# A change to a kernel

A Trainium2 kernel in raw Bass. Each change is traced through the code before it is run; then its result is given, and at the end why.

## The inputs

From the reference program:

~~~python
D_MODEL = 1024
BATCH = 1
SEQ = 512
DEPTH = 2
POOL_GROUPS = 4
POOL_WINDOWS = (2, 4, 8, 16)
POOL_WIDTH = 3 * D_MODEL // 8
POOL_GROUP_DIM = POOL_WIDTH // POOL_GROUPS
CONV_WIDTH = 3 * D_MODEL // 8
HEAD_DIM = 64
DIL_CONFIGS = ((128, 1), (512, 4), (2048, 16))
HEADS_PER_GROUP = 4
ATTN_HEADS = HEADS_PER_GROUP * len(DIL_CONFIGS)
ATTN_WIDTH = ATTN_HEADS * HEAD_DIM
ATTN_OUT_WIDTH = HEADS_PER_GROUP * HEAD_DIM
ROT_DIM = HEAD_DIM // 4
ROPE_THETA = 500000.0
QUERY_BLOCK = 128
N_BRANCHES = 3
IN_SPLITS = (POOL_WIDTH, CONV_WIDTH, CONV_WIDTH, CONV_WIDTH, ATTN_WIDTH, ATTN_WIDTH, ATTN_WIDTH, N_BRANCHES * D_MODEL)
IN_WIDTH = POOL_WIDTH + 3 * CONV_WIDTH + 3 * ATTN_WIDTH + N_BRANCHES * D_MODEL
MEM_LEN = 256
MEM_HEADS = 4
MEM_HEAD_DIM = D_MODEL // 8
MEM_WIDTH = MEM_HEADS * MEM_HEAD_DIM
D_FF = ((8 * D_MODEL // 3 + 127) // 128) * 128
CONV_K = 3
RMS_EPS = 1e-6
GRID_W = 64
CTX_LEN = 256
ROPE_THETA_2 = 10000.0
NORM_EPS = 1e-6
NEG_INF = -1e30
C_V = 64
def setup_inputs(seed=0):
    out = dict(first_inputs(seed))
    for name, value in second_inputs(seed + 1).items():
        if name != "x":
            out[name + "_2"] = value
    return out
def setup_inputs(seed=0):
    import zlib
    import numpy as np
    out = dict(_drawn_inputs(seed))
    spreads = {}
    factors = {'ada_b_2': 5.683,
     'norm_g_2': 3.206,
     'ab_sink_2': 64.0,
     'diff_lambda_2': 8.0,
     'diff_subln_g_2': 8.0,
     'mla_q_norm_g_2': 8.0,
     'mla_kv_norm_g_2': 7.593}
    for name, (base, spread) in spreads.items():
        noise = np.random.default_rng([zlib.crc32(name.encode()), seed]).standard_normal(out[name].shape)
        drawn = base * np.exp(spread * noise) if base else spread * noise
        out[name] = jnp.asarray(drawn.astype(out[name].dtype))
    for name, factor in factors.items():
        out[name] = (out[name] * factor).astype(out[name].dtype)
    return out
~~~

## The kernel

This version passes the check below. Parts that the changes do not touch are left out, as marked.

~~~python
from contextlib import ExitStack
import numpy as np
import concourse.bass as bass
from concourse import mybir
ALU = mybir.AluOpType
ACT = mybir.ActivationFunctionType
F32 = mybir.dt.float32
F32R = mybir.dt.float32r
BF16 = mybir.dt.bfloat16
I32 = mybir.dt.int32
AX_X = mybir.AxisListType.X
P = 128
D = 1024
KT = D // P
SEQ = 512
CTX = 256
TC = SEQ + CTX
DEPTH = 2
FF = 2816
FT = FF // P
FF_PARTS = ((0, 8), (8, 8), (16, 6))
POOL_W = (2, 4, 8, 16)
PG = 96
CW = 384
CT = CW // P
HD = 64
AW = 768
Q1 = 4 * CW
K1 = Q1 + AW
# ... lines 30 to 35 stand in the diff
C_HEADS, C_QL, C_KVL, C_ROPE = 16, 384, 256, 32
AC = 256
MH = 4
# ... lines 39 to 49 left out
class Counts:
    def __init__(self):
        self.here, self.outer = {}, {}
    def start(self, sem, value, view=""):
        self.here[(sem.name, view)] = value
    def next(self, sem, k=1, view=""):
        key = (sem.name, view)
# ... lines 57 to 65 stand in the diff
def two_blocks(nc, A, out):
    with ExitStack() as ctx:
        low = 16512
        high = 229368
        class Region:
            def __init__(self, at, end):
                self.at, self.end = at, end
            def __call__(self, name, shape, dt=F32):
                n = int(np.prod(shape[1:])) * (2 if dt == BF16 else 4)
                t = nc.alloc_sbuf_tensor_at(name, shape, dt, offset=self.at)
                self.at += -(-n // 32) * 32
                assert self.at <= self.end, (name, self.at, self.end)
# ... lines 78 to 86 stand in the diff
        rope_c = keep("rope_c", [P, SEQ])
        rope_s = keep("rope_s", [P, SEQ])
        perm = keep("perm", [P, P])
        ones = keep("ones", [P, P])
        ident = keep("ident", [P, P])
# ... lines 92 to 99 left out
        hh = keep("hh", [P, KT, TC], F32R)
        hl = keep("hl", [P, KT, TC], F32R)
# ... lines 102 to 112 left out
        bih = z("bih", [P, 9, SEQ], F32R)
# ... lines 114 to 123 left out
        mgh = z("mgh", [P, KT, SEQ], F32R)
        mgl = z("mgl", [P, KT, SEQ], F32R)
# ... lines 126 to 128 left out
        poh = z("poh", [P, 4, SEQ], F32R)
        pol = z("pol", [P, 4, SEQ], F32R)
# ... lines 131 to 140 left out
        ofh = z("ofh", [P, 4, SEQ], F32R)
        ofl = z("ofl", [P, 4, SEQ], F32R)
# ... lines 143 to 184 left out
        o3h = z("o3h", [P, KT, SEQ], F32R)
        o3l = z("o3l", [P, KT, SEQ], F32R)
# ... lines 187 to 190 left out
        acc = [ctx.enter_context(nc.psum_tensor(f"acc{i}", [P, 2, 512], F32)) for i in range(2)]
        pt = ctx.enter_context(nc.psum_tensor("pt", [P, 2, 512], F32))
        ob = [ctx.enter_context(nc.psum_tensor(f"ob{i}", [P, 512], F32)) for i in range(2)]
# ... lines 194 to 209 left out
        def sem(name):
            return ctx.enter_context(nc.semaphore(name))
        loaded = sem("loaded")
        mask_in = sem("mask_in")
        ctx_in = sem("ctx_in")
# ... lines 215 to 221 stand in the diff
        acc_free = [sem(f"acc_free{i}") for i in range(2)]
        pt_free = sem("pt_free")
# ... lines 224 to 233 left out
        h_ready = sem("h_ready")
# ... lines 235 to 246 left out
        merged_ready = sem("merged_ready")
        conv_ready = sem("conv_ready")
        silu_ready = sem("silu_ready")
        act_ready = sem("act_ready")
# ... lines 251 to 259 left out
        feat_done, feat_hi, feat_ready = sem("feat_done"), sem("feat_hi"), sem("feat_ready")
# ... lines 261 to 268 left out
        pe_past, dve_past = sem("pe_past"), sem("dve_past")
        def past(e, s):
            e.sem_inc(s, 1)
# ... lines 272 to 274 left out
            return ap.rearrange("p (b n) -> p b n", b=nb(T)[0])
# ... lines 276 to 300 stand in the diff
        def mm3(e, o, wh, wl, xh, xl, first, last):
# ... lines 302 to 319 stand in the diff
        K8 = [(k, k, P) for k in range(KT)]
# ... lines 321 to 323 left out
        def give(e, sems):
            for s in sems:
                e.sem_inc(s, 1)
        def pe_stats(e, c, T):
            b, n = nb(T)
            e.wait_ge(pt_free, c.next(pt_free))
            for k in range(KT):
                e.wait_ge(sq_ready, c.next(sq_ready))
                for i in range(b):
                    mm = e.matmul(pt[:, i, 0:n], ones[:, :], sq[:, k % 2, i * n:i * n + n],
                                  start=k == 0, stop=k == KT - 1)
                mm.then_inc(sq_used, 1)
        def act_rstd(e, c, T, scale=1.0):
# ... lines 337 to 357 left out
        def dve_apply(e, c, src, hi, lo, tiles, segs):
            e.wait_ge(rstd_ready, c.next(rstd_ready))
            tiles = list(tiles)
# ... lines 361 to 365 left out
            for k in tiles:
                if k + 1 in tiles:
                    if k > tiles[0]:
                        e.wait_ge(h_ready, c.next(h_ready, len(segs)))
                    scaled(k + 1)
                for a, b, _, B in segs:
                    e.wait_ge(h_hi, c.next(h_hi))
                    if B is None:
                        e.tensor_tensor(lo[:, k, a:b], t2[:, k % 2, a:b], hi[:, k, a:b].bitcast(F32),
                                        ALU.subtract).then_inc(h_ready, 1)
                    else:
                        e.scalar_tensor_tensor(out=lo[:, k, a:b], in0=t2[:, k % 2, a:b], scalar=B(k),
                                               in1=hi[:, k, a:b].bitcast(F32), op0=ALU.add,
                                               op1=ALU.subtract).then_inc(h_ready, 1)
# ... lines 380 to 397 stand in the diff
            if last:
                e.memset(ysum[:, 0:T], 0.0).then_inc(dve_step, 1)
                e.wait_ge(dve_step, c.next(dve_step))
                past(e, dve_past)
            def body(e, i):
                for j in range(2):
                    if unit:
                        dve_unit(e, c, 0, j)
                    s = c.turn("slab")
                    ym = y[:, bass.ds(2 * i + j, 1), :].rearrange("p o (b n) -> p (o b) n", b=nb(T)[0])
                    e.wait_ge(slab_done, c.next(slab_done))
                    if first:
                        e.tensor_scalar(ym, p3(acc[s], T), 1.0, None, ALU.mult).then_inc(dve_step, 1)
                    else:
                        e.tensor_tensor(ym, p3(acc[s], T), ym, ALU.add).then_inc(dve_step, 1)
                    e.wait_ge(dve_step, c.next(dve_step))
                    e.sem_inc(acc_free[s], 1)
                    if last:
                        e.tensor_tensor(v3(sq[:, j, 0:T], T), ym, ym, ALU.mult).then_inc(dve_step, 1)
                        e.wait_ge(dve_step, c.next(dve_step))
                        e.tensor_tensor(ysum[:, 0:T], ysum[:, 0:T], sq[:, j, 0:T], ALU.add).then_inc(dve_step, 1)
                        e.wait_ge(dve_step, c.next(dve_step))
                if unit:
                    dve_unit_out(e, c, 0, unit[0], i + unit[1])
# ... lines 422 to 424 left out
        def pe_postnorm(e, c, T):
# ... lines 426 to 428 left out
            for i in range(b):
                mm = e.matmul(pt[:, i, 0:n], ones[:, :], ysum[:, i * n:i * n + n], start=True, stop=True)
# ... lines 431 to 449 left out
        def pe_tiles(e, c, tiles, kts, xh, xl, fresh=0, tail_w=None):
            take(e, c, acc_free + [pt_free] + ob_free)
            def post(j):
# ... lines 453 to 456 left out
                if t["kind"] == "rope":
                    M = t["M"]
# ... lines 459 to 468 left out
            for j in range(len(tiles) + 1):
                if j < len(tiles):
                    t = tiles[j]
                    slab(e, c, t["T"], t.get("xh", xh), t.get("xl", xl), t.get("kts", kts), M=t["M"],
                         fresh=fresh if j == 0 else 0, free=False, c0=t.get("c0", 0))
# ... lines 474 to 480 left out
            e.wait_ge(tile_ready, c.next(tile_ready, len(tiles) - out))
# ... lines 482 to 492 stand in the diff
                    t = tiles[j - 1]
                    T, M = t["T"], t["M"]
                    e.wait_ge(slab_done, done if j == N else done - 1)
                    if j >= 3:
                        e.wait_ge(tile_ready, c.next(tile_ready))
                    e.activation(v3(t2raw(j - 1)[0:M, 0:T], T), p3(acc[bank[j - 1]], T, M), ACT.Copy)\
                     .then_inc(raw_ready, 1)
                if j >= 2 and tiles[j - 2]["kind"] != "v":
                    t = tiles[j - 2]
                    e.wait_ge(sum_ready, c.next(sum_ready))
                    e.activation(t["hi"], t.get("arrange", same)(t2[0:t["R"], j % 2, 0:t["T"]]), ACT.Copy)\
                     .then_inc(tile_hi, 1)
            c.next(tile_ready, min(2, N))
# ... lines 506 to 522 left out
        def dve_sum(e, c, t, j):
            T, M = t["T"], t["M"]
# ... lines 525 to 550 left out
        def pe_attention(e, c, its):
            N = len(its)
            take(e, c, acc_free + [pt_free])
            for n in range(N + 2):
                if n < N:
                    t = its[n]
                    S = acc[n % 2][:, :, :].rearrange("p b n -> p (b n)")
# ... lines 558 to 582 left out
        def act_attention(e, c, its):
            N = len(its)
            for n in range(N + 2):
                if n < N:
# ... lines 587 to 590 left out
                    S = acc[s][:, :, :].rearrange("p b n -> p (b n)")[:, c0:c0 + w]
# ... lines 592 to 640 left out
        def pe_diff(e, c, its):
            N = len(its)
            take(e, c, acc_free + [pt_free])
            for n in range(N + 2):
                def scores(m):
                    if n:
                        e.wait_ge(map_ready, c.next(map_ready))
                    for q_hi, q_lo, k_hi, k_lo, c0 in its[n]["maps"][m]:
                        S = acc[m][:, :, :].rearrange("p b n -> p (b n)")
# ... lines 650 to 672 left out
        def act_diff(e, c, its):
            N = len(its)
            for n in range(N + 1):
                def exps(m):
# ... lines 677 to 681 left out
                    S = acc[m][:, :, :].rearrange("p b n -> p (b n)")[:, c0:c0 + w]
# ... lines 683 to 694 left out
        def dve_diff(e, c, its):
# ... lines 696 to 698 left out
            for n in range(N + 2):
                def maxima(m):
                    t, k = its[n], 2 * (n % 2) + m
                    S = acc[m][:, :, :].rearrange("p b n -> p (b n)")[:, t["c0"]:t["c0"] + len(t["v"]) * P]
# ... lines 703 to 735 left out
        def pe_features(e, c, src, nf, nt, normed=KT):
            take(e, c, [pt_free])
            for f in range(nf):
                if f >= normed:
                    e.wait_ge(heads_normed, c.next(heads_normed, nt))
                if f >= (2 if nt == 4 else 1):
                    e.wait_ge(feat_ready, c.next(feat_ready))
                for r in range(nt):
# ... lines 744 to 751 stand in the diff
                src = pt[:, f % 2, :] if nt == 4 else pt[:, :, 0:384]
                dst = hi[:, f, :] if nt == 4 else v3(hi[:, f, :], TC)
                e.activation(arrange(dst), (lambda a: a.rearrange("p (r i) -> p r i", r=4))(src) if arrange is not same else src,
                             ACT.Copy).then_inc(feat_hi, 1)
        def dve_features(e, c, hi, lo, nf, nt, arrange=same, normed=KT):
            for f in range(nf):
# ... lines 758 to 763 left out
                src = pt[:, f % 2, :] if nt == 4 else pt[:, :, 0:384]
                if arrange is not same:
                    src = src.rearrange("p (r i) -> p r i", r=4)
# ... lines 767 to 772 stand in the diff
                w = A["ada_w_2"][bass.ds(l, 1), h * 512:h * 512 + 512, bass.ds(u * AC, AC)]
                e.dma_start(adaw[:, 4 * h:4 * h + 4, :], w.rearrange("o (k p) m -> p (o k) m", p=P)).then_inc(ada_in[h], 16)
        def dve_unit(e, c, b, half=None):
            for k in range(KT) if half is None else range(4 * half, 4 * half + 4):
# ... lines 777 to 790 left out
        def pe_unit(e, c, b):
            e.wait_ge(ada_sums, c.next(ada_sums))
            past(e, pe_past)
            for j in range(AC // P):
                for s in range(2):
                    mm = e.matmul(ob[b][:, 2 * j + s:2 * j + s + 1], adap[:, b, s, j * P:j * P + P], edge[:, 4, 0:1],
                                  start=True, stop=True)
            mm.then_inc(ada_done, 1)
        def dve_unit_out(e, c, b, l, u):
# ... lines 800 to 804 left out
            past(e, dve_past)
        def unit_of(part, down):
            before = sum(n // 2 for _, n in FF_PARTS[:part + down]) + KT // 2 * part
            return 1 + before
# ... lines 809 to 831 stand in the diff
            for p, (_, n) in enumerate(FF_PARTS):
                def up(e, i):
                    if conv:
# ... lines 835 to 841 stand in the diff
                                if conv:
                                    e.activation(zf[:, j, PAD:], acc[s][:, 0, :], ACT.Copy).then_inc(act_step, 1)
# ... lines 844 to 846 left out
                                else:
                                    e.activation(v3(sq[:, j, 0:T], T), p3(acc[s], T), ACT.Silu).then_inc(act_step, 1)
# ... lines 849 to 853 left out
                        if conv:
                            e.wait_ge(conv_ready, c.next(conv_ready))
                            e.activation(sq[:, j, 0:T], t2[:, j, 0:T], ACT.Silu).then_inc(silu_ready, 1)
                turns(e, c, n // 2, up)
                def down(e, i):
# ... lines 859 to 873 stand in the diff
                e.memset(zf[:, :, 0:PAD], 0.0).then_inc(dve_step, 1)
                e.wait_ge(dve_step, c.next(dve_step))
                past(e, dve_past)
            for p, (u0, n) in enumerate(FF_PARTS):
# ... lines 878 to 918 left out
                def body(e, i):
                    for j in range(2):
                        u = (2 * i + j + u0) * P
                        load(e, c, [(0, P, rows_of(up, l, 0, KT, u))])
                        load(e, c, [(0, P, rows_of(up, l, 0, KT, u + FF))])
                turns(e, c, n // 2, body)
                sp_cols(e, c, down, l, n, u0 * P)
        def sp_cols(e, c, W, l, kt, k0=0):
            def body(e, i):
                for j in range(2):
                    load(e, c, [(0, P, rows_of(W, l, k0, kt, (2 * i + j) * P))])
# ... lines 930 to 932 left out
        def _(sp):
# ... lines 934 to 953 left out
            def layer(e, l):
# ... lines 955 to 968 left out
                def gates(e, m):
                    for br in range(3):
                        load(e, c, [(0, P, rows_of(w_in, l, 0, KT, m * P + (G1 + br * D)))])
                    load(e, c, [(0, PG, rows_of(A["w_branch_a"], l, 0, 4, m * P, rows=PG)),
                                (4, P, rows_of(A["w_branch_b"], l, 0, 3, m * P)),
                                (7, P, rows_of(A["w_branch_c"], l, 0, 2, m * P))])
# ... lines 975 to 983 left out
            ab = A["ab_w_in_2"]
# ... lines 985 to 991 left out
            sp.dma_start(sink[:, :], A["ab_sink_2"][0].partition_broadcast(P)).then_inc(mask_in, 16)
# ... lines 993 to 1003 stand in the diff
            sp_cols(sp, c, A["ab_w_out_2"], 0, KT)
            sp_ffn(sp, c, 0, A["ffn_w13_2"], A["ffn_w2_2"])
            w = A["mla_w_in_2"]
            for j in range(2):
                load(sp, c, [(0, P, rows_of(w, 0, 0, KT, j * P))])
# ... lines 1009 to 1014 left out
            def heads_c(e, i):
                for j in range(MH):
                    load(e, c, [(0, P, rows_of(A["mla_wq_b_2"], 0, 0, 3, (MH * i + j) * PG, PG))], PG)
                    load(e, c, [(0, P, rows_of(A["mla_wkv_b_2"], 0, 0, 2, (MH * i + j) * P))])
# ... lines 1019 to 1023 left out
                sp.dma_start(out[0, r * P:r * P + P, :], outb[:, r, :]).then_inc(stored, 16)
            sp.wait_ge(stored, 64)
# ... lines 1026 to 1066 stand in the diff
            def qk(hi, lo, g):
                return dict(kind="rope", M=P, R=P, T=SEQ, hi=by_res_view(hi[:, g, :]), lo=by_res_view(lo[:, g, :]),
                            arrange=by_residue)
            tok = [slice(r, SEQ, RES) for r in range(RES)]
            return ([qk(qh, ql, g) for g in range(3)] + [qk(kh, kl, g) for g in range(3)]
                    + [dict(kind="v", M=P, T=SEQ, n=P, r0=0, tok=tok, v=vt[:, g, :, :]) for g in range(3)])
# ... lines 1073 to 1086 left out
        def tiles_mem():
            ctx_cols = [slice(i * P, i * P + P) for i in range(2)]
            return ([dict(kind="plain", M=P, R=P, T=CTX, hi=kmh[:, a, :], lo=kml[:, a, :]) for a in range(4)]
                    + [dict(kind="v", M=P, T=CTX, n=P, r0=0, tok=ctx_cols, v=vm[:, a, :, :]) for a in range(4)]
                    + [dict(kind="plain", M=P, R=P, T=SEQ, hi=qmh[:, a, :], lo=qml[:, a, :]) for a in range(4)])
# ... lines 1092 to 1096 left out
        def tile_kg():
            return [dict(kind="rope", M=P, R=P, T=TC, hi=kgh[:, :], lo=kgl[:, :]),
                    dict(kind="v", M=P, T=TC, n=P, r0=0, tok=all_tok, v=vg[:, :, :])]
        def tiles_ab():
            return [dict(kind="rope", M=P, R=P, T=TC, hi=qgh[:, :], lo=qgl[:, :]),
                    dict(kind="rope", M=P, R=P, T=TC, hi=qdh[:, :], lo=qdl[:, :]),
                    dict(kind="rope", M=P, R=P, T=TC, hi=kdh[:, :], lo=kdl[:, :]),
                    dict(kind="v", M=P, T=TC, n=P, r0=0, tok=all_tok, v=vd[:, :, :])]
# ... lines 1105 to 1118 left out
        def its_diff(t):
            def keys(m, r):
                rs, cs = slice(m * HD, m * HD + HD), slice(r * P, r * P + P)
                parts = [(0, SEQ), (SEQ, TC)] if r < 4 else [(SEQ, TC)]
                return [(qdh[rs, cs], qdl[rs, cs], kdh[rs, a:b], kdl[rs, a:b], a) for a, b in parts]
            return [dict(maps=[keys(m, r) for m in range(2)], v=[vd[:, i, :] for i in range(0 if r < 4 else 4, 6)],
                         c0=0 if r < 4 else SEQ, scale=HD ** -0.5, dst=ot2[:, r, bass.ds(t * P + 512, P)])
                    for r in range(6)]
        def tile_kr():
            return [dict(kind="rope", M=PG, R=PG, T=TC, hi=kch[0:PG, 0, :], lo=kcl[0:PG, 0, :])]
        def tiles_c():
            out_ = []
            for j in range(MH):
                out_ += [dict(kind="rope", M=PG, R=PG, T=SEQ, hi=qch[0:PG, j, :], lo=qcl[0:PG, j, :],
                              kts=[(k, k, P) for k in range(3)]),
                         dict(kind="kv", M=P, R=HD, T=TC, n=HD, r0=HD, tok=all_tok, v=vc[:, j, :, :],
                              hi=kch[0:HD, j, :], lo=kcl[0:HD, j, :], kts=[(k, 3 + k, P) for k in range(2)])]
            return out_
# ... lines 1137 to 1142 left out
        K9 = [[(k, k, PG) for k in range(4)], [(k, k, P) for k in range(4, 7)], [(k, k, P) for k in range(7, 9)]]
        @block.tensor
        def _(pe):
            c = Counts()
            give(pe, acc_free + [pt_free] + ob_free)
# ... lines 1148 to 1154 stand in the diff
                    if k >= 2:
                        e.wait_ge(lt_out, c.next(lt_out))
                    for r in range(n):
                        tr = e.transpose(acc[k % 2][:, 0, r * P:r * P + P], src[:, r, k * P:k * P + P], ident[:, :])
# ... lines 1159 to 1163 left out
            for t, n in enumerate(PAR_ROWS):
# ... lines 1165 to 1167 left out
                pe.transpose(acc[t % 2][0:w, 0, 0:n], prow[0:n, t, 0:w], ident[0:n, 0:n]).then_inc(lt_done, 1)
# ... lines 1169 to 1179 left out
            give(pe, acc_free)
            def layer(e, l):
                pe_stats(e, c, TC)
                for g in range(4):
# ... lines 1184 to 1230 stand in the diff
                pe_postnorm(e, c, SEQ)
            turns(pe, c, DEPTH, layer)
            pe.wait_ge(cin_in, 16 * DEPTH)
# ... lines 1234 to 1236 left out
            pe_tiles(pe, c, tile_kg(), K8, hh, hl, fresh=2)
            def heads_ab(e, t):
                pe_tiles(e, c, tiles_ab(), K8, hh, hl)
                pe_attention(e, c, its_ab(t))
# ... lines 1241 to 1247 stand in the diff
            pe_postnorm(pe, c, TC)
            pe_stats(pe, c, TC)
            for j in range(5):
                slab(pe, c, SEQ if j < 3 else TC, hh, hl, K8, fresh=2 if j == 0 else 0)
# ... lines 1252 to 1258 stand in the diff
                pe_tiles(e, c, tiles_c(), None, lath, latl)
# ... lines 1260 to 1266 stand in the diff
            pe_postnorm(pe, c, SEQ)
            take(pe, c, acc_free)
            pe.wait_ge(x_ready, KT * (1 + 3 * DEPTH + 2 * DEPTH))
# ... lines 1270 to 1276 left out
        def _(act):
# ... lines 1278 to 1288 left out
            act.wait_ge(set_done, 2 + len(PAR_ROWS))
# ... lines 1290 to 1300 stand in the diff
                        e.wait_ge(pool_ready, c.next(pool_ready))
                    e.activation(ub[0:PG, g % 2, PAD:], acc[s][0:PG, 0, :], ACT.Copy).then_inc(act_step, 1)
# ... lines 1303 to 1305 left out
                    e.wait_ge(sum_ready, c.next(sum_ready))
# ... lines 1307 to 1313 stand in the diff
                        e.wait_ge(bi_ready, c.next(bi_ready))
                    e.activation(bxs[:, i % 2, :], acc[s][:, 0, :], ACT.Copy).then_inc(act_step, 1)
# ... lines 1316 to 1359 stand in the diff
                act_ffn(e, c, SEQ, True, l=l)
                act_postnorm(e, c, SEQ)
            turns(act, c, DEPTH, layer)
# ... lines 1363 to 1404 stand in the diff
            c = Counts()
            for s in (slab_done, tr_done, pv_done):
                c.start(s, 2)
            def turned(e, col0, n, signal):
                for k in range(KT):
                    e.wait_ge(lt_done, c.next(lt_done))
                    e.tensor_copy(xres[:, k, col0:col0 + n * P], acc[k % 2][:, 0, 0:n * P]).then_inc(signal, 1)
            dve.memset(small[:, 63:64], EPS).then_inc(dve_step, 1)
            dve.wait_ge(dve_step, c.next(dve_step))
            for t, n in enumerate(PAR_ROWS):
                w = PG if t == 5 else P
                dve.wait_ge(lt_done, c.next(lt_done))
                dve.tensor_copy(par[0:w, t, 0:n], acc[t % 2][0:w, 0, 0:n]).then_inc(set_done, 1)
# ... lines 1418 to 1438 left out
            def layer(e, l):
# ... lines 1440 to 1515 left out
                def gates(e, m):
                    c.turn("slab"), c.turn("slab"), c.turn("slab")
                    s = c.turn("slab")
                    c.next(slab_done, 3)
                    e.wait_ge(slab_done, c.next(slab_done))
                    e.wait_ge(gate_ready, c.next(gate_ready, 3))
                    for b, o in enumerate((acc[s][:, 0, :], acc[s][:, 1, :], pt[:, 0, :])):
                        e.tensor_tensor(PROD[b], o, GATE[b], ALU.mult).then_inc(dve_step, 1)
                    e.wait_ge(dve_step, c.next(dve_step, 3))
                    e.sem_inc(acc_free[s], 1)
                    e.sem_inc(pt_free, 1)
                    e.sem_inc(gates_used, 1)
                    for b in (1, 2):
                        e.tensor_tensor(PROD[0], PROD[0], PROD[b], ALU.add).then_inc(dve_step, 1)
                        e.wait_ge(dve_step, c.next(dve_step))
                    m_h = mgh[:, bass.ds(m, 1), :].rearrange("p o n -> p (o n)")
                    m_l = mgl[:, bass.ds(m, 1), :].rearrange("p o n -> p (o n)")
                    e.tensor_scalar(m_h, PROD[0], 1.0, None, ALU.mult).then_inc(dve_step, 1)
                    e.wait_ge(dve_step, c.next(dve_step))
                    e.tensor_tensor(m_l, PROD[0], m_h.bitcast(F32), ALU.subtract).then_inc(merged_ready, 1)
                    e.wait_ge(merged_ready, c.next(merged_ready))
# ... lines 1537 to 1621 left out
            def heads_c(e, i):
                dve_tiles(e, c, tiles_c())
                dve_attention(e, c, its_c(i))
# ... lines 1625 to 1681 left out
    half = mybir.dt.np(BF16)
# ... lines 1683 to 1696 left out
~~~

## The check

Each version is built for the chip and then run in the instruction-level simulator with its race detector on. The run must end, and the outputs must be finite and agree with the reference within bounds. A version can fail by a data race, a semaphore race, a deadlock, NaN or inf, wrong values, a read of memory that it has not written, or a refusal by the build. The simulator fills memory that was never written with NaN and refuses most reads of bytes that still belong to an earlier tile.

## Change 1, to the kernel above

~~~diff
--- before.py
+++ after.py
@@ -30,6 +30,7 @@
 V1 = K1 + AW
 G1 = V1 + AW
 RES = 4
+RING = 3
 MW = 512
 EPS = 1e-6
 PAD = 16
@@ -57,9 +58,11 @@
         self.here[key] = self.here.get(key, 0) + k
         return self.outer.get(key, 0) + self.here[key]
     def turn(self, what):
+        return self.count(what) % 2
+    def count(self, what):
         n = self.here.get(what, 0)
         self.here[what] = n + 1
-        return n % 2
+        return n
 def turns(e, c, n, body):
     for i in range(n):
         body(e, i)
@@ -78,9 +81,9 @@
                 return t
         keep = Region(low, high)
         xres = keep("xres", [P, KT, TC])
-        wraw = keep("wraw", [P, 2, 9, P])
-        whi = keep("whi", [P, 2, 9, P], F32R)
-        wlo = keep("wlo", [P, 2, 9, P], F32R)
+        wraw = nc.alloc_sbuf_tensor_at("wraw", [P, RING, 9, P], F32, offset=keep.at)
+        wlo = keep("wlo", [P, RING, 9, P], F32R)
+        whi = keep("whi", [P, RING, 9, P], F32R)
         par = keep("par", [P, 6, P])
         cur = keep("cur", [P, 136])
         cur2 = keep("cur2", [P, 2, 6, KT])
@@ -215,7 +218,7 @@
         cin_in = sem("cin_in")
         zone_free = sem("zone_free")
         stored = sem("stored")
-        landed = [sem(f"slab_landed{i}") for i in range(2)]
+        landed = [sem(f"slab_landed{i}") for i in range(RING)]
         hi_ready = sem("slab_hi_ready")
         lo_ready = sem("slab_lo_ready")
         slab_done = sem("slab_done")
@@ -276,25 +279,37 @@
         def p3(ps, T, M=P):
             b, n = nb(T)
             return ps[0:M, 0:b, 0:n]
-        def load(e, c, parts, width=P):
-            s = c.turn("slab")
-            e.wait_ge(lo_ready, c.next(lo_ready))
-            for k0, rows, src in parts:
-                n = src.shape[1]
-                e.dma_start(wraw[0:rows, s, k0:k0 + n, 0:width], src).then_inc(landed[s], 16)
+        slabs = []
+        slabs = []
+        def load(e, c, parts, width=P, cols=None):
+            n = len(slabs)
+            s = n % RING
+            tiles = {(rows, k0, k0 + src.shape[1]) for k0, rows, src in parts}
+            slabs.append((sorted(tiles), width * (2 if cols else 1), len(parts)))
+            if n >= RING:
+                e.wait_ge(slab_done, 2 + n - RING + 1)
+            for (k0, rows, src), m in zip(parts, cols or [0] * len(parts)):
+                e.dma_start(wraw[0:rows, s, k0:k0 + src.shape[1], m:m + width], src).then_inc(landed[s], 16)
         def rows_of(W, l, k0, n, col, width=P, rows=P):
             w = W[bass.ds(l, 1), k0:k0 + n * rows, bass.ds(col, width)]
             return w.rearrange("o (k p) m -> p (o k) m", p=rows)
-        def head(e, c, kt, dmas=1):
-            s = c.turn("slab")
-            e.wait_ge(landed[s], c.next(landed[s], 16 * dmas))
-            e.wait_ge(slab_done, c.next(slab_done, view="slot"))
-            e.activation(whi[:, s, 0:kt, :], wraw[:, s, 0:kt, :], ACT.Copy).then_inc(hi_ready, 1)
-        def tail(e, c, kt):
-            s = c.turn("slab")
-            e.wait_ge(hi_ready, c.next(hi_ready))
-            e.tensor_tensor(wlo[:, s, 0:kt, :], wraw[:, s, 0:kt, :],
-                            whi[:, s, 0:kt, :].bitcast(F32), ALU.subtract).then_inc(lo_ready, 1)
+        def head(e, c):
+            n = c.count("head")
+            if n < len(slabs):
+                s, (tiles, w, dmas) = n % RING, slabs[n]
+                e.wait_ge(landed[s], c.next(landed[s], 16 * dmas))
+                for rows, a, b in tiles:
+                    e.activation(whi[0:rows, s, a:b, 0:w], wraw[0:rows, s, a:b, 0:w], ACT.Copy).then_inc(hi_ready, 1)
+        def tail(e, c, n):
+            s, (tiles, w, _) = n % RING, slabs[n]
+            for rows, a, b in tiles:
+                e.wait_ge(hi_ready, c.next(hi_ready))
+                e.tensor_tensor(wlo[0:rows, s, a:b, 0:w], wraw[0:rows, s, a:b, 0:w],
+                                whi[0:rows, s, a:b, 0:w].bitcast(F32), ALU.subtract).then_inc(lo_ready, 1)
+        def weights(e, c):
+            n = c.count("weights")
+            e.wait_ge(lo_ready, c.next(lo_ready, len(slabs[n][0])))
+            return n % RING
         def passed(c):
             c.turn("acc")
             c.next(slab_done)
@@ -302,18 +317,17 @@
             e.matmul(o, wh, xh, start=first, stop=False)
             e.matmul(o, wh, xl, start=False, stop=False)
             return e.matmul(o, wl, xh, start=False, stop=last)
-        def slab(e, c, T, xh, xl, kts, M=P, fresh=0, free=True, c0=0, w0=0):
-            s = c.turn("slab")
-            e.wait_ge(lo_ready, c.next(lo_ready))
+        def slab(e, c, T, xh, xl, kts, M=P, fresh=0, free=True, c0=0, w0=0, ready=h_ready):
+            w, s = weights(e, c), c.turn("slab")
             if free:
                 e.wait_ge(acc_free[s], c.next(acc_free[s]))
             b, n = nb(T)
             for j, (k, xk, rows) in enumerate(kts):
                 if fresh:
-                    e.wait_ge(h_ready, c.next(h_ready, fresh))
+                    e.wait_ge(ready, c.next(ready, fresh, view="slab"))
                 for i in range(b):
                     cols = slice(c0 + i * n, c0 + i * n + n)
-                    mm = mm3(e, acc[s][0:M, i, 0:n], whi[0:rows, s, k, w0:w0 + M], wlo[0:rows, s, k, w0:w0 + M],
+                    mm = mm3(e, acc[s][0:M, i, 0:n], whi[0:rows, w, k, w0:w0 + M], wlo[0:rows, w, k, w0:w0 + M],
                              xh[0:rows, xk, cols], xl[0:rows, xk, cols], j == 0, j == len(kts) - 1)
             mm.then_inc(slab_done, 1)
             return s
@@ -380,18 +394,18 @@
             e.wait_ge(h_ready, c.next(h_ready, 2 * len(segs)))
         def dve_prenorm(e, c, segs):
             dve_apply(e, c, xres, hh, hl, range(KT), segs)
-        def pe_linear_y(e, c, T, xh, xl, kt, unit=False):
+        def pe_linear_y(e, c, T, xh, xl, kt, ready, unit=False):
             kts = [(k, k, P) for k in range(kt)]
             def body(e, i):
-                for _ in range(2):
-                    slab(e, c, T, xh, xl, kts)
+                for j in range(2):
+                    slab(e, c, T, xh, xl, kts, fresh=1 if i + j == 0 else 0, ready=ready)
                 if unit:
                     pe_unit(e, c, 0)
             turns(e, c, KT // 2, body)
-        def act_linear_y(e, c, kt):
+        def act_linear_y(e, c):
             def body(e, i):
                 for _ in range(2):
-                    head(e, c, kt)
+                    head(e, c)
                     passed(c)
             turns(e, c, KT // 2, body)
         def dve_linear_y(e, c, T, y, first=True, last=True, unit=None):
@@ -482,11 +496,11 @@
             give(e, acc_free + [pt_free] + ob_free)
         def t2raw(j):
             return sq[:, j % 2, :]
-        def act_tiles(e, c, tiles, heads):
+        def act_tiles(e, c, tiles):
             N, bank = len(tiles), []
             for j in range(N + 2):
                 if j < N:
-                    head(e, c, *heads[j])
+                    head(e, c)
                     bank.append(c.turn("acc"))
                     done = c.next(slab_done)
                 if 1 <= j <= N:
@@ -744,8 +758,7 @@
                     o = pt[:, f % 2, r * P:r * P + P] if nt == 4 else pt[:, r // 3, r % 3 * P:r % 3 * P + P]
                     tr = e.transpose(o, src[:, r, f * P:f * P + P], ident[:, :])
                 tr.then_inc(feat_done, 1)
-            e.wait_ge(feat_ready, c.next(feat_ready, 2 if nt == 4 else 1))
-            give(e, [pt_free])
+            c.next(feat_ready, 2 if nt == 4 else 1)
         def act_features(e, c, hi, nf, nt, arrange=same):
             for f in range(nf):
                 e.wait_ge(feat_done, c.next(feat_done))
@@ -767,6 +780,8 @@
                 h = hi[:, f, :] if nt == 4 else v3(hi[:, f, :], TC)
                 l_ = lo[:, f, :] if nt == 4 else v3(lo[:, f, :], TC)
                 e.tensor_tensor(arrange(l_), src, arrange(h).bitcast(F32), ALU.subtract).then_inc(feat_ready, 1)
+            e.wait_ge(feat_ready, c.next(feat_ready, nf))
+            give(e, [pt_free])
         def act_unit(e, c, l, u):
             for h in range(2):
                 e.wait_ge(ada_used, c.next(ada_used))
@@ -809,23 +824,18 @@
         def pe_ffn(e, c, T, ah, al, fresh, units=False):
             for p, (_, n) in enumerate(FF_PARTS):
                 def up(e, i):
-                    for _ in range(4):
-                        slab(e, c, T, hh, hl, K8)
+                    for j in range(4):
+                        slab(e, c, T, hh, hl, K8, fresh=fresh if p + i + j == 0 else 0)
                     if units:
                         pe_unit(e, c, 0)
-                if p == 0:
-                    e.wait_ge(h_ready, c.next(h_ready, KT * fresh))
-                    past(e, pe_past)
                 if units and p == 0:
                     c.next(ada_sums)
                 turns(e, c, n // 2, up)
                 if units and p == 0:
                     c.next(ada_sums, -1)
                     pe_unit(e, c, 1)
-                e.wait_ge(act_ready, c.next(act_ready, n))
-                past(e, pe_past)
-                pe_linear_y(e, c, T, ah, al, n, units)
-        def act_ffn(e, c, T, conv, last=False, l=None):
+                pe_linear_y(e, c, T, ah, al, n, act_ready, units)
+        def act_ffn(e, c, T, conv, l=None):
             if conv:
                 act_unit(e, c, l, 0)
                 e.dma_start(cin[:, :, :], A["ctx_2"][0].rearrange("(r p) d -> p r d", p=P)).then_inc(cin_in, 16)
@@ -835,7 +845,7 @@
                         act_unit(e, c, l, i + unit_of(p, False))
                     for j in range(2):
                         for part in range(2):
-                            head(e, c, KT)
+                            head(e, c)
                             s = c.turn("acc")
                             if part == 0:
                                 e.wait_ge(slab_done, c.next(slab_done))
@@ -859,15 +869,9 @@
                     if conv:
                         act_unit(e, c, l, i + unit_of(p, True))
                     for _ in range(2):
-                        head(e, c, KT)
+                        head(e, c)
                         passed(c)
-                if last and p == len(FF_PARTS) - 1:
-                    turns(e, c, KT // 2 - 1, down)
-                    head(e, c, KT)
-                    passed(c)
-                    passed(c)
-                else:
-                    turns(e, c, KT // 2, down)
+                turns(e, c, KT // 2, down)
         def dve_ffn(e, c, T, y, ah, al, conv, l=None):
             if conv:
                 dve_unit(e, c, 1)
@@ -993,11 +997,7 @@
             sp.dma_start(subg[:, :], A["diff_subln_g_2"][0].partition_broadcast(P)).then_inc(mask_in, 16)
             sp.dma_start(lamv[:, :, :], A["diff_lambda_2"][0].partition_broadcast(P)).then_inc(mask_in, 16)
             def heads_ab(e, t):
-                s = c.turn("slab")
-                e.wait_ge(lo_ready, c.next(lo_ready))
-                for half in range(2):
-                    e.dma_start(wraw[:, s, 0:KT, half * HD:half * HD + HD],
-                                rows_of(ab, 0, 0, KT, t * HD + half * 256, HD)).then_inc(landed[s], 16)
+                load(e, c, [(0, P, rows_of(ab, 0, 0, KT, t * HD + half * 256, HD)) for half in range(2)], HD, (0, HD))
                 for col in (512, 1280, 1792):
                     load(e, c, [(0, P, rows_of(ab, 0, 0, KT, t * P + col))])
             turns(sp, c, 4, heads_ab)
@@ -1026,41 +1026,8 @@
         @block.gpsimd
         def _(pool):
             c = Counts()
-            for s in range(2):
-                pool.memset(wraw[:, s, :, :], 0.0).then_inc(lo_ready, 1)
-            def cols(e, kt, n):
-                def body(e, i):
-                    for _ in range(2):
-                        tail(e, c, kt)
-                turns(e, c, n // 2, body)
-            def ffn(e):
-                for _, n in FF_PARTS:
-                    cols(e, KT, 2 * n)
-                    cols(e, n, KT)
-            def layer(e, l):
-                cols(e, KT, 4 + 9 - 1)
-                tail(e, c, KT)
-                tail(e, c, 4)
-                cols(e, KT, 18)
-                def gates(e, m):
-                    for _ in range(3):
-                        tail(e, c, KT)
-                    tail(e, c, 9)
-                turns(e, c, KT, gates)
-                cols(e, KT, 8 + 12)
-                cols(e, 4, KT)
-                ffn(e)
-            turns(pool, c, DEPTH, layer)
-            cols(pool, KT, 2 + 16 + KT)
-            ffn(pool)
-            cols(pool, KT, 6)
-            def heads_c(e, i):
-                for _ in range(MH):
-                    tail(e, c, 3)
-                    tail(e, c, 2)
-            turns(pool, c, C_HEADS // MH, heads_c)
-            cols(pool, KT, KT)
-            ffn(pool)
+            for n in range(len(slabs)):
+                tail(pool, c, n)
         def by_residue(ap):
             return ap.rearrange("p (i r) -> p r i", r=RES)
         def tiles_1(j):
@@ -1148,7 +1115,6 @@
             for s in (slab_done, sq_used, tr_done, pv_done, ada_used):
                 pe.sem_inc(s, 2)
             pe.sem_inc(gates_used, 1)
-            c.start(lo_ready, 2)
             def turn_tokens(e, src, n):
                 take(e, c, acc_free)
                 for k in range(KT):
@@ -1184,47 +1150,44 @@
                     slab(e, c, SEQ, hh, hl, K8, M=PG, fresh=2 if g == 0 else 0)
                 for i in range(3 * CT):
                     slab(e, c, SEQ, hh, hl, K8)
-                s = c.turn("slab")
-                e.wait_ge(lo_ready, c.next(lo_ready))
+                ws, s = weights(e, c), c.turn("slab")
                 take(e, c, [acc_free[s], pt_free])
                 e.wait_ge(pool_ready, c.next(pool_ready, 4))
                 for g in range(4):
                     o = (acc[s] if g < 2 else pt)[0:PG, g % 2, :]
-                    mm = mm3(e, o, whi[0:PG, s, g, 0:PG], wlo[0:PG, s, g, 0:PG], poh[0:PG, g, :], pol[0:PG, g, :],
+                    mm = mm3(e, o, whi[0:PG, ws, g, 0:PG], wlo[0:PG, ws, g, 0:PG], poh[0:PG, g, :], pol[0:PG, g, :],
                              True, True)
                 mm.then_inc(slab_done, 1)
                 for j in range(2):
                     pe_tiles(e, c, tiles_1(j), K8, hh, hl)
                     pe_attention(e, c, its_1(j))
                 pe_features(e, c, ot1, 2, 4)
+                c.next(feat_ready, 2, view="slab")
                 e.wait_ge(bi_ready, c.next(bi_ready, 4 + CT))
                 past(e, pe_past)
                 def gates(e, m):
                     for _ in range(3):
                         slab(e, c, SEQ, hh, hl, K8)
-                    s = c.turn("slab")
-                    e.wait_ge(lo_ready, c.next(lo_ready))
+                    ws, s = weights(e, c), c.turn("slab")
                     take(e, c, [acc_free[s], pt_free])
                     for o, ks in zip((acc[s][:, 0, :], acc[s][:, 1, :], pt[:, 0, :]), K9):
                         for n, (k, _, rows) in enumerate(ks):
-                            mm = mm3(e, o, whi[0:rows, s, k, :], wlo[0:rows, s, k, :], bih[0:rows, k, :],
+                            mm = mm3(e, o, whi[0:rows, ws, k, :], wlo[0:rows, ws, k, :], bih[0:rows, k, :],
                                      bil[0:rows, k, :], n == 0, n == len(ks) - 1)
                     mm.then_inc(slab_done, 1)
                 turns(e, c, KT, gates)
-                e.wait_ge(merged_ready, c.next(merged_ready, KT))
-                past(e, pe_past)
-                pe_linear_y(e, c, SEQ, mgh, mgl, KT)
+                pe_linear_y(e, c, SEQ, mgh, mgl, KT, merged_ready)
                 pe_postnorm(e, c, SEQ)
                 pe_stats(e, c, SEQ)
                 for _ in range(KT):
-                    e.wait_ge(h_ready, c.next(h_ready))
+                    e.wait_ge(h_ready, c.next(h_ready, view="slab"))
                 tiles = tiles_mem()
                 for t in tiles[:8]:
                     t["c0"] = SEQ
                 pe_tiles(e, c, tiles, K8, hh, hl)
                 pe_attention(e, c, its_mem())
                 pe_features(e, c, otm, 4, 4)
-                pe_linear_y(e, c, SEQ, ofh, ofl, 4)
+                pe_linear_y(e, c, SEQ, ofh, ofl, 4, feat_ready)
                 pe_postnorm(e, c, SEQ)
                 pe_stats(e, c, SEQ)
                 pe_ffn(e, c, SEQ, act1h, act1l, 1, units=True)
@@ -1241,7 +1204,7 @@
                 pe_diff(e, c, its_diff(t))
             turns(pe, c, 4, heads_ab)
             pe_features(pe, c, ot2, KT, 6, normed=4)
-            pe_linear_y(pe, c, TC, hh, hl, KT)
+            pe_linear_y(pe, c, TC, hh, hl, KT, feat_ready)
             pe_postnorm(pe, c, TC)
             pe_stats(pe, c, TC)
             pe_ffn(pe, c, TC, acth, actl, 2)
@@ -1252,7 +1215,7 @@
                 if j in (2, 4):
                     pe_postnorm(pe, c, SEQ if j < 3 else TC)
             pe.wait_ge(ctx_in, 96)
-            pe.wait_ge(h_ready, c.next(h_ready, 5))
+            pe.wait_ge(h_ready, c.next(h_ready, 5, view="slab"))
             pe_tiles(pe, c, tile_kr(), K8, hh, hl)
             pe.wait_ge(kr_ready, 2 * (MH - 1))
             def heads_c(e, i):
@@ -1260,7 +1223,7 @@
                 pe_attention(e, c, its_c(i))
             turns(pe, c, C_HEADS // MH, heads_c)
             pe_features(pe, c, ot3, KT, 4)
-            pe_linear_y(pe, c, SEQ, o3h, o3l, KT)
+            pe_linear_y(pe, c, SEQ, o3h, o3l, KT, feat_ready)
             pe_postnorm(pe, c, SEQ)
             pe_stats(pe, c, SEQ)
             pe_ffn(pe, c, SEQ, act1h, act1l, 1)
@@ -1290,11 +1253,12 @@
             act.activation(rope_c[:, :], turn_n[:, :], ACT.Sin).then_inc(act_step, 1)
             act.wait_ge(act_step, c.next(act_step, 2))
             act.sem_inc(tables_ready, 1)
-            head(act, c, KT)
+            head(act, c)
+            head(act, c)
             def layer(e, l):
                 act_prenorm(e, c, TC, segs_a())
                 for g in range(4):
-                    head(e, c, KT)
+                    head(e, c)
                     s = c.turn("acc")
                     e.wait_ge(slab_done, c.next(slab_done))
                     if g >= 2:
@@ -1307,7 +1271,7 @@
                     e.activation(poh[0:PG, g, :], t2[0:PG, g % 2, 0:SEQ], ACT.Copy).then_inc(pool_hi, 1)
                 c.next(pool_ready, 2)
                 for i in range(CT):
-                    head(e, c, KT)
+                    head(e, c)
                     s = c.turn("acc")
                     e.wait_ge(slab_done, c.next(slab_done))
                     if i == 2:
@@ -1316,44 +1280,44 @@
                     e.wait_ge(act_step, c.next(act_step))
                     e.sem_inc(in_ready, 1)
                     e.sem_inc(acc_free[s], 1)
-                    head(e, c, KT)
+                    head(e, c)
                     passed(c)
-                    head(e, c, KT if i < 2 else 4)
+                    head(e, c)
                     passed(c)
                     e.wait_ge(sum_ready, c.next(sum_ready))
                     e.activation(bih[:, 4 + i, :], t2[:, i % 2, 0:SEQ], ACT.Copy).then_inc(bi_hi, 1)
                 c.next(bi_ready, 2)
-                head(e, c, KT)
+                head(e, c)
                 passed(c)
                 for g in range(4):
                     e.wait_ge(sum_ready, c.next(sum_ready))
                     e.activation(bih[0:PG, g, :], t2[0:PG, g % 2, 0:SEQ], ACT.Copy).then_inc(bi_hi, 1)
                 c.next(bi_ready, 4)
                 for j in range(2):
-                    act_tiles(e, c, tiles_1(j), [(KT,)] * 9)
+                    act_tiles(e, c, tiles_1(j))
                     act_attention(e, c, its_1(j))
                 act_features(e, c, bih[:, 7:9, :], 2, 4, by_residue)
                 def gates(e, m):
                     e.wait_ge(gates_used, c.next(gates_used))
                     for b in range(3):
-                        head(e, c, *((KT,) if b < 2 else (9, 3)))
+                        head(e, c)
                         s = c.turn("acc")
                         e.wait_ge(slab_done, c.next(slab_done))
                         e.activation(GATE[b], acc[s][:, 0, :], ACT.Sigmoid).then_inc(act_step, 1)
                         e.wait_ge(act_step, c.next(act_step))
                         e.sem_inc(gate_ready, 1)
                         e.sem_inc(acc_free[s], 1)
-                    head(e, c, KT)
+                    head(e, c)
                     passed(c)
                 turns(e, c, KT, gates)
-                act_linear_y(e, c, KT)
+                act_linear_y(e, c)
                 act_postnorm(e, c, SEQ)
                 act_prenorm(e, c, SEQ, segs_m())
-                act_tiles(e, c, tiles_mem(), [(KT,)] * 11 + [(4,)])
+                act_tiles(e, c, tiles_mem())
                 act_attention(e, c, its_mem())
                 act_features(e, c, ofh, 4, 4)
                 for i in range(KT):
-                    head(e, c, 4 if i < KT - 1 else KT)
+                    head(e, c)
                     passed(c)
                 act_postnorm(e, c, SEQ)
                 act_prenorm(e, c, SEQ, segs_f())
@@ -1363,42 +1327,41 @@
             act.wait_ge(lam_in, 1)
             act.activation(small[:, 46:48], small[:, 44:46], ACT.Exp).then_inc(lam_out, 1)
             act_prenorm(act, c, TC, segs_2(0))
-            act_tiles(act, c, tile_kg(), [(KT,), (KT, 2)])
-            def turn_ab(e, t, last):
-                act_tiles(e, c, tiles_ab(), [(KT,)] * 3 + [(KT,) if last else (KT, 2)])
+            act_tiles(act, c, tile_kg())
+            def turn_ab(e, t):
+                act_tiles(e, c, tiles_ab())
                 act_attention(e, c, its_ab(t))
                 act_diff(e, c, its_diff(t))
-            turns(act, c, 3, lambda e, t: turn_ab(e, t, False))
-            turn_ab(act, 3, True)
+            turns(act, c, 4, turn_ab)
             act.wait_ge(ss_ready, 1)
             act.activation(hss[:, :], hss[:, :], ACT.Ln, bias=small[:, 63:64], scale=1.0 / P).then_inc(act_step, 1)
             act.wait_ge(act_step, c.next(act_step))
             act.activation(hss[:, :], hss[:, :], ACT.Exp, scale=-0.5).then_inc(subn_ready, 1)
             act_features(act, c, hh, KT, 6)
-            act_linear_y(act, c, KT)
+            act_linear_y(act, c)
             act_postnorm(act, c, TC)
             act_prenorm(act, c, TC, segs_2(3))
             act_ffn(act, c, TC, False)
             act_postnorm(act, c, TC)
             act_prenorm(act, c, TC, segs_2(0))
             for j in range(5):
-                head(act, c, KT)
+                head(act, c)
                 passed(c)
                 if j in (2, 4):
                     T = SEQ if j < 3 else TC
                     act.wait_ge(ystat_done, c.next(ystat_done))
                     act_rstd(act, c, T, D / (C_QL if j < 3 else C_KVL))
                     act_apply(act, c, lath, range(3) if j < 3 else range(3, 5), segs_lat(T))
-            act_tiles(act, c, tile_kr(), [(3,)])
+            act_tiles(act, c, tile_kr())
             def heads_c(e, i):
-                act_tiles(e, c, tiles_c(), [(2,), (3,)] * (MH - 1) + [(2,), (KT,)])
+                act_tiles(e, c, tiles_c())
                 act_attention(e, c, its_c(i))
             turns(act, c, C_HEADS // MH, heads_c)
             act_features(act, c, o3h, KT, 4)
-            act_linear_y(act, c, KT)
+            act_linear_y(act, c)
             act_postnorm(act, c, SEQ)
             act_prenorm(act, c, SEQ, segs_2(3)[:1])
-            act_ffn(act, c, SEQ, False, last=True)
+            act_ffn(act, c, SEQ, False)
             act_postnorm(act, c, SEQ)
         @block.vector
         def _(dve):
~~~

### Trace

1. The diff in order.
   - RING = 3. `turn` is split into `turn` and `count`.
   - wraw, wlo and whi get three slots, with wraw allocated at wlo's offset. landed becomes three semaphores.
   - `load` records each slab in `slabs` and waits on slab_done. `head`, `tail` and `weights` read that list, and `slab` gains `ready`.
   - `pe_linear_y` and `pe_ffn` wait tile by tile on merged_ready, feat_ready, act_ready and h_ready.
   - `pe_features` no longer gives pt_free; `dve_features` does.
   - heads_ab uses `load` with `cols`. The GpSimd block loses its memsets and its hand-written schedule.
   - PE drops `c.start(lo_ready, 2)` and uses view "slab". ACT calls `head` twice up front and drops its shape arguments.

2. Space. Before, three tensors took 2·9·128·4 = 9216 bytes each, 27648 in all. Now wlo and whi take 13824 each, again 27648, and wraw adds nothing. `offset=keep.at` is read before `keep("wlo", ...)` moves it, so wraw and wlo are the same bytes. The footprint is unchanged.

3. Is the aliasing sound inside one slab? The DMA fills wraw, ACT copies it to whi, and GpSimd runs `wlo = wraw - whi.bitcast(F32)` with input and output at the same elements. ACT must have finished reading wraw first: `tail` waits for hi_ready tile by tile, and hi_ready is attached to the ACT copy of that same tile. Each core works on its own partitions, so nothing crosses cores. All operands are SBUF, which GpSimd may use.

4. Can load n overwrite slot n % 3 while slab n-3 is in use? The wait is `slab_done >= 2 + n - RING + 1`, which equals n.
   - PE first adds 2, and slab k completes at 2+k+1, so the value n means slab n-3 is complete. For n=3 it waits for 3, which is slab 0; for n=100, 100, which is slab 97.
   - Slab n-3 itself waited for lo_ready, hence hi_ready, hence landed. All readers and writers of the slot are therefore behind it.
   - ACT's write of whi for n follows landed, so it is ordered as well. The Trainium skill's PE page says matmuls complete in program order, so one increment on the last matmul covers the slab.

5. Counts on landed. `head` adds 16·dmas: 16 for a plain slab, 48 for the gate slab with three DMAs, 32 for heads_ab. The next load of that slot starts only after slab_done, which follows this wait, so no foreign increment can fill it. The full sum is awaited, as the Trainium skill's DMA page requires.

6. Tiles and lo_ready.
   - The gate slab gives (96,0,4), (128,4,7), (128,7,9): three hi_ready, three lo_ready, and `weights` adds len = 3.
   - heads_ab has two parts with equal (128,0,8), which the set merges into one tile of width 64·2 = 128. The DMAs go to columns 0:64 and 64:128.
   - The memset increments are gone, and so is PE's start value 2.

7. Without the memset, does PE read a weight column nobody wrote? Gates read `whi[0:rows, ws, k, :]` with rows 96, 128, 128, matching the tiles. heads_c reads M=PG with width PG over k 0..2, and M=P with k 0..1. The pool slab reads 0:PG by 0:PG. The loads for that slab, for the four M=PG projections and for `tile_kr` are left out. Columns must be loaded for those products to mean anything, and old `load` always began at column 0, so M columns would have been needed already.

8. Does running two heads ahead deadlock? At slab n ACT now runs head n+2, which needs load n+2, hence slab n-1 done. The old code ran head n+1, waiting slab_done "slot" n+2 = 2+(n-1)+1, also slab n-1 done. The PE dependency is identical, so act_tiles, the gates and FFN keep their progress.
   - SP could still block between loads. Then ACT would need two slabs loaded past the point rather than one.
   - At the mla section two loads are printed before the left-out lines 1009 to 1014. Lines 985 to 991 are not printed either, but the pattern leaves two slabs for kg. The waits there cannot be checked.
   - Head n+2 past the end is cut by `if n < len(slabs)`.

9. Is `slabs` complete when read? The sync function stands before gpsimd, tensor, scalar and vector in the text, and `turns` unrolls in Python. The printed block form gives no sign of later tracing. The doubled `slabs = []` is harmless.

10. h_ready on PE. Every printed use has moved to view "slab": layer start 16, mem 8, FFN 8·fresh in the first slab (`p + i + j == 0`, eight k's), `tile_kg` 16, mla 16, then 5. Totals equal the old ones. DVE increments once per k and segment in k order, so 2(k+1) means tile k is ready.

11. merged_ready: `m_l` increments it once per m, after m_h was awaited through dve_step. Waiting k+1 before reading mgh[k] and mgl[k] is enough. Later slabs skip the wait, but slab 0 has consumed all eight. act_ready was awaited n per part, one per tile; its increments lie in left-out lines, in tile order on one DVE queue as far as can be inferred.

12. feat_ready. View "" in pe_features advances nf-2 plus 2 (or nf-1 plus 1), so nf in total. View "slab" gets an explicit 2 for ot1, then 4, 8, 8 from linear_y with kt = 4, 8, 8. Both views agree at every phase: layer 0 ends at 6, layer 1 at 12. DVE's feat_ready comes after ACT's feat_hi for the same f, so hi and lo are both present.

13. pt_free now comes from DVE after its wait for nf features. Could PE rewrite pt early? linear_y writes acc and, in units, ob; the next pt users call `take` or wait on pt_free. The token is handed over once per phase, so no two increments compete for one wait. ACT's reads of pt are covered by feat_hi before feat_ready.

14. `past(e, pe_past)` was removed in three places. No printed line waits on pe_past, and lines 266 to 268 are left out; nothing printed depends on its count.

15. Weighing. The riskiest new access is the DMA into wraw over wlo bytes still feeding PE. It is closed by `e.wait_ge(slab_done, 2 + n - RING + 1)`. What remains open is SP waits in left-out lines combined with the deeper lookahead, and load widths not shown. No printed line leads to a failure, so the forecast is that the version passes.

Verdict before the run: it passes the check (chance of passing: 77 in 100).

### Result

The version passed the check.

## Why change 1 passed

A near version read memory that it had not written, or went out of bounds:

~~~text
RuntimeError: Attempt to read data for sbuf tensor wraw_50 (id: 7) accessed memory that's potentially conflicting with
  - wlo_51 (line 78, 
~~~

From that version to this one (the hunks that bear on the fault; 4 others are left out):

~~~diff
--- before.py
+++ after.py
@@ -281,15 +281,14 @@
             return ps[0:M, 0:b, 0:n]
         slabs = []
-        def load(e, c, parts, width=P, cols=(0, 0, 0)):
+        slabs = []
+        def load(e, c, parts, width=P, cols=None):
             n = len(slabs)
             s = n % RING
-            slabs.append((max(k0 + src.shape[1] for k0, _, src in parts), len(parts)))
-            if n < RING:
-                e.wait_ge(lo_ready, n + 1)
-            else:
+            tiles = {(rows, k0, k0 + src.shape[1]) for k0, rows, src in parts}
+            slabs.append((sorted(tiles), width * (2 if cols else 1), len(parts)))
+            if n >= RING:
                 e.wait_ge(slab_done, 2 + n - RING + 1)
-            for (k0, rows, src), m in zip(parts, cols):
-                k = src.shape[1]
-                e.dma_start(wraw[0:rows, s, k0:k0 + k, m:m + width], src).then_inc(landed[s], 16)
+            for (k0, rows, src), m in zip(parts, cols or [0] * len(parts)):
+                e.dma_start(wraw[0:rows, s, k0:k0 + src.shape[1], m:m + width], src).then_inc(landed[s], 16)
         def rows_of(W, l, k0, n, col, width=P, rows=P):
             w = W[bass.ds(l, 1), k0:k0 + n * rows, bass.ds(col, width)]
@@ -298,12 +297,18 @@
             n = c.count("head")
             if n < len(slabs):
-                s, (kt, dmas) = n % RING, slabs[n]
+                s, (tiles, w, dmas) = n % RING, slabs[n]
                 e.wait_ge(landed[s], c.next(landed[s], 16 * dmas))
-                e.activation(whi[:, s, 0:kt, :], wraw[:, s, 0:kt, :], ACT.Copy).then_inc(hi_ready, 1)
-        def tail(e, c, n, kt):
-            s = n % RING
-            e.wait_ge(hi_ready, n + 1)
-            e.tensor_tensor(wlo[:, s, 0:kt, :], wraw[:, s, 0:kt, :],
-                            whi[:, s, 0:kt, :].bitcast(F32), ALU.subtract).then_inc(lo_ready, 1)
+                for rows, a, b in tiles:
+                    e.activation(whi[0:rows, s, a:b, 0:w], wraw[0:rows, s, a:b, 0:w], ACT.Copy).then_inc(hi_ready, 1)
+        def tail(e, c, n):
+            s, (tiles, w, _) = n % RING, slabs[n]
+            for rows, a, b in tiles:
+                e.wait_ge(hi_ready, c.next(hi_ready))
+                e.tensor_tensor(wlo[0:rows, s, a:b, 0:w], wraw[0:rows, s, a:b, 0:w],
+                                whi[0:rows, s, a:b, 0:w].bitcast(F32), ALU.subtract).then_inc(lo_ready, 1)
+        def weights(e, c):
+            n = c.count("weights")
+            e.wait_ge(lo_ready, c.next(lo_ready, len(slabs[n][0])))
+            return n % RING
         def passed(c):
             c.turn("acc")
@@ -1025,8 +1027,6 @@
         def _(pool):
             c = Counts()
-            for s in range(RING):
-                pool.memset(wraw[:, s, :, :], 0.0).then_inc(lo_ready, 1)
-            for n, (kt, _) in enumerate(slabs):
-                tail(pool, c, n, kt)
+            for n in range(len(slabs)):
+                tail(pool, c, n)
         def by_residue(ap):
             return ap.rearrange("p (i r) -> p r i", r=RES)
~~~

The riskiest point is `wraw` at wlo's offset (`offset=keep.at`, taken before `keep("wlo", ...)`). After slab n-3, those bytes hold its `wlo`; only the DMA of slab n makes them `wraw` again. A head or tail may therefore read only what that DMA wrote. `load` records this as `(rows, k0, k0 + src.shape[1])` plus a width. Both `e.activation(whi[0:rows, s, a:b, 0:w], wraw[0:rows, s, a:b, 0:w], ACT.Copy)` and `tail` follow it. Overwriting is held by `e.wait_ge(slab_done, 2 + n - RING + 1)`, equal to n, where slab n-3 signals n.

The near version recorded only `max(k0 + src.shape[1] ...)` and read `wraw[:, s, 0:kt, :]`: all 128 rows and columns. Its memset covers only the first use of a slot. A gate slab fills rows 0:96 of k 0 to 3, and the `mla_wq_b_2` loads of heads_c (width PG) fill columns 0:96, so old `wlo` bytes were read as `wraw`. The message says this of wraw_50 and wlo_51; which slab came first is not named. The rule, refusal of bytes of another tensor, is the checker's, from the message. PE reads only `0:rows` and its M columns, so harm on a chip is doubtful; not run.

The trace in hindsight. The forecast was right. 

Step 4's slab_done arithmetic decided the overwrite side. Steps 3 and 4 test the order, not which rows and columns the DMA rewrote. Step 7 compares PE's reads with the tiles, but never asks whether head or tail read rows or columns the DMA left as `wlo`; step 15 ranks the DMA write riskiest instead. Steps 12 and 13 omit that gates read `bih` tiles 7 and 8, which `bi_ready` (4 + 3) does not cover; the gate slab's `take` of `pt_free`, now given after DVE's `feat_ready` wait, does.

Steps 7, 8, 11 and 14 rested partly on left-out lines; the pass settles their deadlock and load-width doubts in the simulator only.

To carry over. When two tensors are laid over the same bytes and reused in a ring, check that every read under one name covers only rows, tiles and columns rewritten under that name since the other was written, in addition to checking the order.
